# A change to a kernel

A Trainium2 kernel in raw Bass. Each change is traced through the code before it is run; then its result is given, and at the end why.

## The inputs

From the reference program:

~~~python
D_MODEL = 1024
BATCH = 1
SEQ = 2048
DEPTH = 1
DEC_BATCH = 8
DEC_SEQ = 1
PAST_LEN = 16384
PAGE_SIZE = 128
HEAD_DIM = 128
RET_HEADS = 4
RET_W = RET_HEADS * HEAD_DIM
MLA_HEADS = 4
MLA_NOPE = 128
MLA_ROPE = 64
MLA_V = 128
MLA_W = MLA_HEADS * MLA_V
Q_LORA = 384
KV_LORA = 256
MEM_HEADS = 4
MEM_W = MEM_HEADS * HEAD_DIM
N_MEM = 256
D_MIX = RET_W + MLA_W + MEM_W
RET_CHUNK = 128
Q_BLOCK = 128
ROPE_BASE = 10000.0
EPS = 1e-6
MLA_SCALE = (MLA_NOPE + MLA_ROPE) ** -0.5
MEM_SCALE = HEAD_DIM ** -0.5
IN_SIZES = (RET_W, RET_W, RET_W, Q_LORA, KV_LORA, MLA_ROPE, MEM_W, D_MIX)
D_IN = RET_W * 3 + Q_LORA + KV_LORA + MLA_ROPE + MEM_W + D_MIX
kernel_name = 'hybrid_retention_mla_memory_step'
_drawn_inputs = setup_inputs
def setup_inputs(seed: int = 0) -> dict:
    key = jax.random.key(seed)
    ks = jax.random.split(key, 24)
    f32 = jnp.float32
    N_PAGES = PAST_LEN // PAGE_SIZE
    n_used = DEC_BATCH * N_PAGES
    N_PHYS = n_used + n_used // 4
    nrm = lambda k, shape, scale: jax.random.normal(k, shape, f32) * scale
    gain = lambda k, shape: 1.0 + 0.02 * jax.random.normal(k, shape, f32)
    perm = jax.random.permutation(ks[6], N_PHYS)
    page_table = perm[:n_used].reshape(DEC_BATCH, N_PAGES).astype(jnp.int32)
    return {
        'x_prompt': nrm(ks[0], (BATCH, SEQ, D_MODEL), 1.0),
        'x_sample': nrm(ks[1], (DEC_BATCH, DEC_SEQ, D_MODEL), 1.0),
        'mem_prompt': nrm(ks[2], (BATCH, N_MEM, D_MODEL), 1.0),
        'cache_ckv': nrm(ks[3], (DEPTH, N_PHYS, PAGE_SIZE, KV_LORA), 1.0),
        'cache_kpe': nrm(ks[4], (DEPTH, N_PHYS, PAGE_SIZE, MLA_ROPE), 1.0),
        'page_table': page_table,
        'state_ret': nrm(ks[5], (DEPTH, DEC_BATCH, RET_HEADS, HEAD_DIM, HEAD_DIM), 0.1),
        'cache_mem_k': nrm(ks[7], (DEPTH, DEC_BATCH, N_MEM, MEM_HEADS, HEAD_DIM), 1.0),
        'cache_mem_v': nrm(ks[8], (DEPTH, DEC_BATCH, N_MEM, MEM_HEADS, HEAD_DIM), 1.0),
        'norm_g': gain(ks[9], (DEPTH, D_MODEL)),
        'w_in': nrm(ks[10], (DEPTH, D_MODEL, D_IN), D_MODEL ** -0.5),
        'ret_gn_g': gain(ks[11], (DEPTH, RET_W)),
        'mla_qnorm_g': gain(ks[12], (DEPTH, Q_LORA)),
        'w_uq': nrm(ks[13], (DEPTH, Q_LORA, MLA_HEADS, MLA_NOPE + MLA_ROPE), Q_LORA ** -0.5),
        'w_uk': nrm(ks[14], (DEPTH, KV_LORA, MLA_HEADS, MLA_NOPE), KV_LORA ** -0.5),
        'mla_kvnorm_g': gain(ks[15], (DEPTH, KV_LORA)),
        'w_uv': nrm(ks[16], (DEPTH, KV_LORA, MLA_HEADS, MLA_V), KV_LORA ** -0.5),
        'mem_norm_g': gain(ks[17], (DEPTH, D_MODEL)),
        'w_mem_kv': nrm(ks[18], (DEPTH, D_MODEL, 2 * MEM_W), D_MODEL ** -0.5),
        'w_out': nrm(ks[19], (DEPTH, D_MIX, D_MODEL), D_MIX ** -0.5),
        'final_norm_g': gain(ks[20], (D_MODEL,)),
    }
def setup_inputs(seed=0):
    import zlib
    import numpy as np
    out = dict(_drawn_inputs(seed))
    spreads = {}
    factors = {'cache_ckv': 8.0,
     'cache_kpe': 8.0,
     'ret_gn_g': 71.991,
     'mla_qnorm_g': 8.0,
     'mla_kvnorm_g': 8.994,
     'mem_norm_g': 23.714,
     'final_norm_g': 25.174,
     'cache_mem_k': 7.934,
     'cache_mem_v': 6.682}
    for name, (base, spread) in spreads.items():
        noise = np.random.default_rng([zlib.crc32(name.encode()), seed]).standard_normal(out[name].shape)
        drawn = base * np.exp(spread * noise) if base else spread * noise
        out[name] = __import__('jax').numpy.asarray(drawn.astype(out[name].dtype))
    for name, factor in factors.items():
        out[name] = (out[name] * factor).astype(out[name].dtype)
    return out
~~~

## The kernel

This version passes the check below. Parts that the changes do not touch are left out, as marked.

~~~python
from contextlib import ExitStack
import numpy as np
import concourse.bass as bass
from concourse import mybir
F32 = mybir.dt.float32
F32R = mybir.dt.float32r
I32 = mybir.dt.int32
ALU = mybir.AluOpType
ACT = mybir.ActivationFunctionType
AX_X = mybir.AxisListType.X
RMAX = bass.bass_isa.ReduceOp.max
P = 128
D = 1024
# ... lines 14 to 17 left out
HEADS = 4
# ... lines 19 to 28 left out
KD = D // P
BLOCKS = SEQ // P
# ... lines 31 to 36 left out
        self.at = base
    def up(self, n=1):
        self.at = self.at + n
        return self.at
class Room:
    def __init__(self, nc, ctx, tag):
        self.nc, self.ctx, self.tag, self.sems = nc, ctx, tag, []
# ... lines 44 to 48 left out
    def sem(self, name):
        self.sems.append(self.nc.alloc_semaphore(f"{self.tag}_{name}"))
        return self.sems[-1]
# ... lines 52 to 73 left out
SW = 2 * P
QUAD = 4
# ... lines 76 to 81 left out
EARLY = MEM_TILES + KEY_TILES
HALF = KD // 2
# ... lines 84 to 108 left out
def project(nc, t):
    with ExitStack() as ctx:
# ... lines 111 to 113 left out
        raw = r.sb("raw", [P, 2, KD, SW])
        wh = [r.sb("wh0", [P, KD, SW], F32R)]
        wl = [r.sb("wl0", [P, KD, SW], F32R)]
# ... lines 117 to 122 left out
        with ExitStack() as early:
            def first(name, shape, dt=F32):
                return early.enter_context(nc.sbuf_tensor(f"pn_{name}", shape, dt))
# ... lines 126 to 149 left out
        w_in = [r.sem(f"w_in{j}") for j in range(2)]
# ... lines 151 to 163 left out
        with nc.Block() as block:
# ... lines 165 to 182 left out
            def _(sp):
# ... lines 184 to 198 left out
                sp.dma_start(gain[:, :], t["mem_norm_g"].to_broadcast([P, D])).then_inc(gain_in, 16)
# ... lines 200 to 203 left out
                sp.dma_start(gain[:, :], t["norm_g"].to_broadcast([P, D])).then_inc(gain_in, 16)
# ... lines 205 to 259 left out
            def stage_free(eng, n):
                at = (n - EARLY) // 2
                if at >= 2:
                    eng.wait_ge(st_out[at % 2], 16 * (at // 2))
# ... lines 264 to 271 left out
            def _(act):
# ... lines 273 to 278 left out
                def high_part(b):
                    for half in range(1 if b == SAMPLE else 2):
# ... lines 281 to 283 left out
                        if b == SAMPLE:
                            act.copy(xsT[:, :, :].rearrange("p k b -> p (k b)"), ps_t[:, h % 2, 0, 0:KD * DEC]).then_inc(xs_ok, 1)
                        elif b < 2:
                            act.copy(xmT[:, chunk, b * P:(b + 1) * P], ps_t[:, h % 2, :, :]).then_inc(xm_ok, 1)
                        else:
                            act.copy(xh[:, chunk, (b - 2) * P:(b - 1) * P], ps_t[:, h % 2, :, :]).then_inc(hi_ok, 1)
                def early_tile(n):
                    act.wait_ge(mm_ok, n + 1)
                    to, w = early_target(n)
                    act.copy(to, ps[:, n % QUAD, 0:w]).then_inc(ev_act, 1)
                def split(s):
                    w = STRIPES[s][2]
                    act.wait_ge(w_in[s % 2], 16 * (MEM_STRIPES // 2 + s // 2 + 1))
# ... lines 297 to 301 left out
                    act.copy(wh[s % 2][:, :, 0:w], raw[:, s % 2, :, 0:w]).then_inc(w_hi, 1)
# ... lines 303 to 349 left out
            def _(dve):
# ... lines 351 to 361 left out
                def scale(q, u):
                    w = of_pair(q)[0]
                    at = x[0:w, (2 * q + u) % 4, :]
                    dve.scalar_tensor_tensor(at, at, stat[0:w, q % 2, 1, u:u + 1], gain[0:w, :], ALU.mult, ALU.mult).then_inc(xn_ok, 1)
# ... lines 366 to 369 left out
                def low_part(b):
                    for half in range(2):
                        h = 2 * (b - 2) + half
                        at = slice(half * HALF, (half + 1) * HALF), slice((b - 2) * P, (b - 1) * P)
                        dve.wait_ge(hi_ok, h + 1)
                        dve.tensor_tensor(xl[:, at[0], at[1]], ps_t[:, h % 2, :, :], xh[:, at[0], at[1]], ALU.subtract).then_inc(lo_ok, 1)
# ... lines 376 to 379 left out
                def split(s):
                    w = STRIPES[s][2]
                    dve.wait_ge(w_hi, s + 1)
                    dve.tensor_tensor(wl[s % 2][:, :, 0:w], raw[:, s % 2, :, 0:w], wh[s % 2][:, :, 0:w], ALU.subtract).then_inc(w_lo, 1)
                def rotate(n):
# ... lines 385 to 395 left out
                    for a in range(2):
                        last = dve.tensor_tensor(by_sin[:, :, a * half:(a + 1) * half], z[:, :, 1 - a, :],
# ... lines 398 to 456 left out
            def _(pe):
                def turn(b):
                    pe.wait_ge(xn_ok, b + 1)
                    for half in range(1 if b == SAMPLE else 2):
# ... lines 461 to 463 left out
                        elif h >= 6:
                            pe.wait_ge(lo_ok, h - 5)
# ... lines 466 to 469 left out
                        else:
                            for k in range(HALF):
                                at = (half * HALF + k) * P
# ... lines 473 to 477 left out
                def memory_tile(n):
# ... lines 479 to 481 left out
                    pe.wait_ge(w_in[m % 2], 16 * (m // 2 + 1))
# ... lines 483 to 509 left out
                def sample_rows(s, u):
                    w = STRIPES[s][2]
                    if u == rows_at(s)[0]:
# ... lines 513 to 517 left out
                        for k in range(KD):
                            at = k % QUAD * 32
# ... lines 520 to 540 left out
                for u in range(BLOCKS):
                    pe.wait_ge(lo_ok, 2 * (u + 1))
# ... lines 543 to 555 left out
        self.sem = sem
    def start(self, eng):
        eng.sem_inc(self.sem, 2)
    def of(self, b, ago=0):
# ... lines 560 to 568 left out
def prepare_plan():
    tiles = [("turn", 0, k) for k in TURNS_OF[0:2]]
# ... lines 571 to 574 left out
                tiles = tiles + [("turn", 0, k) for k in TURNS_OF[2:]]
            if i + 1 < BATCHES and 0 <= m - TURN_AFTER < len(TURNS_OF):
                tiles.append(("turn", i + 1, TURNS_OF[m - TURN_AFTER]))
    act, dve, at = Count(), Count(), Count(-1)
# ... lines 579 to 590 left out
        elif k in ("pe0", "pe1"):
# ... lines 592 to 595 left out
        elif k in ("pe0s", "pe1s"):
# ... lines 597 to 606 left out
class Begin:
    def __init__(self, nc, ctx, early):
        def sb(to, name, shape, dt=F32R):
# ... lines 610 to 613 left out
        self.arrived = nc.alloc_semaphore("begin_arrived")
def prompt_latent_prepare(nc, t, begin):
    with ExitStack() as ctx:
# ... lines 617 to 646 left out
        (zk_in, rot0_in, gk_in, gq_in, ident_in, k_in, v_in, q_in, chain, sq_ok, ckv_ok, kp_ok, normed, mm_ok, act_ok, dve_ok, w_hi, w_lo, r_ok, kp_out) = [
            r.sem(n) for n in ("zk_in rot0_in gk_in gq_in ident_in k_in v_in q_in chain sq_ok ckv_ok kp_ok normed mm_ok act_ok dve_ok w_hi w_lo r_ok "
# ... lines 649 to 654 left out
        index = {x: g for g, x in enumerate(tiles)}
# ... lines 656 to 662 left out
        with nc.Block() as block:
# ... lines 664 to 700 left out
            def _(pool):
# ... lines 702 to 705 left out
                def load_turned(i):
                    if i >= 2:
                        pool.wait_ge(dve_ok, free[index["prod", i - 2, "pe1s"]][1])
# ... lines 709 to 738 left out
            def _(act):
# ... lines 740 to 747 left out
                def high_part(g):
# ... lines 749 to 753 left out
                    if k in ("pe0s", "pe1s"):
                        act.wait_ge(r_ok, 2 * i + int(k[2]) + 1)
                        act.copy(st[:, stage[g] % STAGES, 0, :], turned[:, :]).then_inc(act_ok, 1)
                        return
                    act.wait_ge(mm_ok, g + 1)
                    if k == "kp":
                        if i >= 2:
                            act.wait_ge(kp_out, 16 * (i - 1))
                        act.copy(kpT[:, i % 2, :], ps[:, g % BANKS, :]).then_inc(act_ok, 1)
                    elif what == "turn":
                        if i >= 2:
                            act.wait_ge(mm_ok, index["prod", i - 2, "pe1s"] + 1)
                        act.copy(xT[:, i % 2, 0, part(k), :], ps[:, g % BANKS, :]).then_inc(act_ok, 1)
                    else:
                        act.copy(st[:, stage[g] % STAGES, 0, :], ps[:, g % BANKS, :]).then_inc(act_ok, 1)
# ... lines 769 to 771 left out
                act.copy(w_k[:, 0, :, :], raw_k[:, :, :]).then_inc(w_hi, 1)
                act.wait_ge(v_in, 16)
                act.copy(w_v[:, 0, :, :], raw_v[:, :, :]).then_inc(w_hi, 1)
                for g, (what, i, k) in enumerate(tiles):
# ... lines 776 to 779 left out
                    if i == 0 and k == "cq2":
                        act.wait_ge(q_in, 16)
                        act.copy(w_n[:, 0, :, :, :], raw_q[:, :, :, 0:HD]).then_inc(w_hi, 1)
                    if what == "prod" and i == 0 and k == "v1":
# ... lines 784 to 786 left out
                        last.then_inc(w_hi, 1)
            @block.vector
            def _(dve):
# ... lines 790 to 802 left out
                def norm(i, n):
                    j = i % 2
                    if n == 0:
                        if i >= 1:
                            dve.wait_ge(mm_ok, index["turn", i - 1, "cq2"] + 1)
# ... lines 808 to 810 left out
                        for x in range(BATCH4):
                            last = dve.scalar_tensor_tensor(ckvn[:, j, x, :], zc[:, j, x, QL:QL + KVL], stat[:, 1, 1, x:x + 1],
                                                            gains[:, QL:], ALU.mult, ALU.mult)
                        last.then_inc(ckv_ok, 1)
                    elif n == 1:
# ... lines 816 to 822 left out
                        dve.tensor_tensor(k_parts[:, :, 1, :], kpe[:, j, :, :], k_parts[:, :, 0, :], ALU.subtract).then_inc(kp_ok, 1)
                    else:
                        dve.wait_ge(gq_in, 16)
                        for x in range((n - 2) * 2, (n - 1) * 2):
                            last = dve.scalar_tensor_tensor(cqn[:, x, :], zc[:, j, x, 0:QL], stat[:, 1, 0, x:x + 1], gains[:, 0:QL],
# ... lines 828 to 830 left out
                def weights(n):
                    dve.wait_ge(w_hi, n + 1)
                    if n == 0:
                        dve.tensor_tensor(w_k[:, 1, :, :], raw_k[:, :, :], w_k[:, 0, :, :], ALU.subtract).then_inc(w_lo, 1)
                    elif n == 1:
                        dve.tensor_tensor(w_v[:, 1, :, :], raw_v[:, :, :], w_v[:, 0, :, :], ALU.subtract).then_inc(w_lo, 1)
                    elif n == 2:
                        dve.tensor_tensor(w_n[:, 1, :, :, :], raw_q[:, :, :, 0:HD], w_n[:, 0, :, :, :], ALU.subtract).then_inc(w_lo, 1)
                    else:
                        dve.tensor_tensor(w_p[:, 1, 0, :, :, :], raw_q[:, :, :, HD:], w_p[:, 0, 0, :, :, :], ALU.subtract)
                        for _, here, there in halves:
                            last = dve.tensor_tensor(w_p[:, 1, 1, :, :, here], raw_q[:, :, :, HD + there.start:HD + there.stop],
                                                     w_p[:, 0, 1, :, :, here], ALU.subtract)
                        last.then_inc(w_lo, 1)
                def low_part(g):
# ... lines 846 to 854 left out
                    if k in ("pe0s", "pe1s"):
# ... lines 856 to 861 left out
                        dve.tensor_tensor(st[:, o, 1, :], turned[:, :], st[:, o, 0, :], ALU.subtract).then_inc(dve_ok, 1)
                        return
                    dve.wait_ge(act_ok, high[g])
                    if what == "turn":
                        dve.tensor_tensor(xT[:, i % 2, 1, part(k), :], bank, xT[:, i % 2, 0, part(k), :], ALU.subtract).then_inc(dve_ok, 1)
                    else:
                        o = stage[g] % STAGES
                        dve.tensor_tensor(st[:, o, 1, :], bank, st[:, o, 0, :], ALU.subtract).then_inc(dve_ok, 1)
# ... lines 870 to 891 left out
            def _(pe):
                THREE = ((0, 0), (1, 0), (0, 1))
                def turn(g):
# ... lines 895 to 911 left out
                def product(g):
                    _, i, k = tiles[g]
                    j = i % 2
                    if k == "k0":
                        pe.wait_ge(dve_ok, low[index["turn", i, "ckv1"]])
# ... lines 917 to 919 left out
                    if k == "q0":
                        pe.wait_ge(dve_ok, low[index["turn", i, "cq2"]])
# ... lines 922 to 928 left out
                    steps = [(c, a, b) for c in chunks for a, b in THREE]
                    for c, a, b in steps:
                        first, last = (c, a, b) == steps[0], (c, a, b) == steps[-1]
                        if k[0] == "k":
                            mm = pe.matmul(out, w_k[:, a, c, head], xT[:, j, b, 3 + c, :], start=first, stop=last)
                        elif k[0] == "v":
                            mm = pe.matmul(out, xT[:, j, b, 3 + c, head], w_v[:, a, c, :], start=first, stop=last)
                        elif k[0] == "q":
# ... lines 937 to 941 left out
                for g, (what, i, k) in enumerate(tiles):
# ... lines 943 to 945 left out
                    if what == "turn":
                        turn(g)
# ... lines 948 to 950 left out
AHEAD = 2
ROWS = AHEAD + 1
RING = 4
PAIR = 2 * P
PAIRS_Q = BLOCKS // 2
class Ahead:
    def __init__(self, nc, ctx):
        def sb(name, shape, dt=F32R):
            return ctx.enter_context(nc.sbuf_tensor(f"ahead_{name}", shape, dt))
        self.raw = [sb(f"raw{c}", [P, 2, D], F32) for c in range(3)]
        self.wh, self.wl = [sb(n, [P, 2, D]) for n in ("wh", "wl")]
        self.cat, self.gate = [sb(n, [P, JC, P], F32) for n in ("cat", "gate")]
        self.ch, self.cl = [sb(n, [P, JC, P]) for n in ("ch", "cl")]
# ... lines 964 to 970 stand in the diff
    with ExitStack() as ctx:
        r = Room(nc, ctx, "la")
        r.sems.append(begin.arrived)
        def of_head(name, b, j):
            return (early if b == 0 else ctx).enter_context(nc.sbuf_tensor(f"la_{name}{b}_{j}", [P, 2, WIDE], F32R))
# ... lines 976 to 979 left out
        ahead = Ahead(nc, last)
        assert AHEAD_COLS == 4 * 2 * SEQ
        for name, of in (("keys", keys), ("query", query), ("q_rot", q_rot), ("value", value)):
# ... lines 983 to 991 left out
        cat = r.sb("cat", [P, 2, PAIR])
        ps_s = r.ps("ps_s", [P, 3, 512])
        ps_p = r.ps("ps_p", [P, RING, 512])
        ps_o = r.ps("ps_o", [P, 512])
        consts, chain, s_ps, s_ok, bias_ok, exp_ok, row_ok, pT_ps, ph_ok, pl_ok, pv_ps, cat_ok = [r.sem(n) for n in (
            "consts chain s_ps s_ok bias_ok exp_ok row_ok pT_ps ph_ok pl_ok pv_ps cat_ok").split()]
# ... lines 998 to 1004 stand in the diff
            return [(c, min(CHUNK, n - c)) for c in range(0, n, CHUNK)]
        first_chunk, first_group = [[0, 0]], [0]
        for u in range(len(units)):
            mid = first_chunk[u][0] + len(chunks(u, 0))
            first_chunk[u][1] = mid
            first_chunk.append([mid + len(chunks(u, 1)), 0])
            first_group.append(first_group[-1] + units[u][1] + 1)
        steps = [(u, g) for u, (_, p) in enumerate(units) for g in range(0, p + 1, 2)]
        def width(u, g):
            return 2 * PAIR - P if g == units[u][1] else 2 * PAIR
        def groups(u, g):
            return range(g, min(g + 2, units[u][1] + 1))
        def score_items(u):
            return [("score", u, (q, n)) for q in range(2) for n in range(len(chunks(u, q)))] if u < len(units) else []
        def with_ends(items, nexts):
            for n, (what, u, (q, c)) in enumerate(items):
                yield (what, u, (q, c))
                if c == len(chunks(u, q)) - 1:
                    yield ("exp", u, q)
                if n % 2 == 1 and nexts:
                    yield nexts.pop(0)
            yield from nexts
        def order():
            for u in range(AHEAD):
                yield from with_ends(score_items(u), [])
            for q in range(2):
                yield ("norm", 0, q)
            yield ("turn",) + steps[0]
# ... lines 1033 to 1051 stand in the diff
                sp.dma_start(causal[:, :], t["c_causal"]).then_inc(consts, 16)
                for u, (h, p) in enumerate(units):
                    sp.wait_ge(cat_ok, u + 1)
                    sp.dma_start(t["s_cat"][2 * p:2 * p + 2, :, W3 + h * P:W3 + (h + 1) * P].rearrange("x p q -> p x q"),
                                 cat[:, u % 2, :].rearrange("p (x q) -> p x q", x=2)).then_inc(cat_out[u % 2], 16)
                    if u == LAST:
                        sp.wait_ge(pv_ps, first_group[LAST])
                        for c in range(3):
                            sp.dma_start(ahead.raw[c][:, :, :], w_rows[:, 2 * c:2 * c + 2, :]).then_inc(ahead.w_in[c], 16)
                        sp.dma_start(gate0, t["s_zt"][W3:, 0:P].rearrange("(j p) q -> p j q", p=P)).then_inc(ahead.gate_in, 16)
# ... lines 1062 to 1069 stand in the diff
                    b = h % 2
                    if h >= 2:
                        pool.wait_ge(pv_ps, first_group[(h - 1) * PAIRS_Q])
                    for j in range(BATCHES):
                        cols = slice(j * WIDE, (j + 1) * WIDE)
# ... lines 1075 to 1085 left out
            def _(dve):
                link = linker(dve, chain)
                def score(u, q, n):
                    s, at = u % ROWS, first_chunk[u][q]
# ... lines 1090 to 1092 left out
                    dve.wait_ge(s_ps, at + n + 1)
                    m = causal[:, 8 * P - w * P:] if n == len(chunks(u, q)) - 1 else causal[:, 0:w * P]
                    dve.tensor_tensor_reduce(out=row[:, s, q, c * P:(c + w) * P], in0=ps_s[:, (at + n) % 3, 0:w * P],
# ... lines 1096 to 1102 left out
                def normalise(u, q):
                    s = u % ROWS
                    n = (2 * units[u][1] + q + 1) * P
# ... lines 1106 to 1108 left out
                def low_part(u, g):
# ... lines 1110 to 1112 left out
                    dve.tensor_tensor(pl[:, n % RING, 0:w], ps_p[:, n % RING, 0:w], ph[:, n % RING, 0:w], ALU.subtract).then_inc(pl_ok, 1)
                dve.wait_ge(consts, 16)
                for what, u, n in order():
                    if what == "score":
                        score(u, *n)
                    elif what == "exp":
# ... lines 1119 to 1139 stand in the diff
                def exp(u, q):
                    s = u % ROWS
                    n = (2 * units[u][1] + q + 1) * P
                    act.wait_ge(bias_ok, 2 * u + q + 1)
                    act.activation(row[:, s, q, 0:n], row[:, s, q, 0:n], ACT.Exp, bias=soft[:, s, q, 1:2], scale=MLA_SCALE,
                                   accum_out=soft[:, s, q, 2:3]).then_inc(exp_ok, 1)
                def high_part(u, g):
                    n = first_group[u] + g
                    w = width(u, g)
                    act.wait_ge(pT_ps, n + 1)
                    if n >= RING:
                        act.wait_ge(pv_ps, n - RING + 1)
                    act.copy(ph[:, n % RING, 0:w], ps_p[:, n % RING, 0:w]).then_inc(ph_ok, 1)
# ... lines 1153 to 1170 stand in the diff
                            act.wait_ge(cat_out[u % 2], 16 * (u // 2))
                        act.copy(cat[:, u % 2, :], ps_o[:, 0:PAIR]).then_inc(cat_ok, 1)
            @block.tensor
            def _(pe):
                arrived = set()
                def score(u, q, n):
                    h, p = units[u]
# ... lines 1178 to 1191 left out
                    at = first_chunk[u][q] + n
                    if at >= 3:
                        pe.wait_ge(s_ok, at - 2)
                    out, of = ps_s[:, at % 3, 0:w * P], slice(0, w * P)
# ... lines 1196 to 1201 left out
                def turn(u, g):
                    h, p = units[u]
# ... lines 1204 to 1208 left out
                    at = 0
                    for x in range(2):
                        for q in range(1 if x == 1 and g == p else 0, 2):
                            of = row[:, u % ROWS, q, (2 * g + x) * P:(2 * g + x + 1) * P]
                            mm = pe.transpose(ps_p[:, n % RING, at:at + P], of, ident[:, :])
                            at = at + P
                    mm.then_inc(pT_ps, 1)
                def values(u, g):
                    h, p = units[u]
# ... lines 1218 to 1246 left out
def merge(nc, t, ahead, ident):
    with ExitStack() as ctx:
        r = Room(nc, ctx, "mg")
        r.sems.extend(ahead.sems)
        wh = r.sb("wh", [P, JC - 2, D], F32R)
        wl = r.sb("wl", [P, JC - 2, D], F32R)
# ... lines 1253 to 1255 left out
        cat = [ahead.cat, r.sb("cat1", [P, JC, P])]
        gate = [ahead.gate, r.sb("gate1", [P, JC, P])]
        silu = r.sb("silu", [P, JC, P])
        gated = r.sb("gated", [P, JC, P])
        ch = [ahead.ch, r.sb("ch1", [P, JC, P], F32R)]
        cl = [ahead.cl, r.sb("cl1", [P, JC, P], F32R)]
        h = r.sb("h", [P, D])
        stat = r.sb("stat", [P, 4])
        s_cat = r.sb("s_cat", [P, JC, DEC])
        s_silu = r.sb("s_silu", [P, JC, DEC])
        s_stat = r.sb("s_stat", [DEC, 4])
        ps = r.ps("ps", [P, 2, D])
        ps_g = r.ps("ps_g", [P, JC, DEC])
        ps_s = r.ps("ps_s", [P, 512])
        ps_f = r.ps("ps_f", [DEC, D])
        (consts, w_ok, chain, s_in, s_gate_ps, s_silu_ok, s_gated_ok, s_clear, s_mm, s_rows_ok, s_ps, s_chain, s_y_ok,
         s_out) = [r.sem(n) for n in ("consts w_ok chain s_in s_gate_ps s_silu_ok s_gated_ok s_clear s_mm s_rows_ok s_ps "
                                      "s_chain s_y_ok s_out").split()]
        w_in = ahead.w_in + [r.sem(f"w_in{c}") for c in range(3, JC // 2)]
# ... lines 1275 to 1277 left out
        w_hi = r.sem("w_hi")
        silu_ok, gated_ok, hi_ok, lo_ok, y_ps, h_ok, y_ok = [
            Mark(r.sem(n)) for n in "silu_ok gated_ok hi_ok lo_ok y_ps h_ok y_ok".split()]
        flat = "p j q -> p (j q)"
        y, x = ahead.raw[1], ahead.raw[2]
        raw = [ahead.raw[0][:, :, :], y[:, :, :], x[:, :, :], wraw[:, 0, :, :], wraw[:, 1, :, :], ahead.raw[0][:, :, :]]
        s_x, s_y, s_rows = wraw[0:DEC, 0, 0, :], wraw[0:DEC, 0, 1, :], wraw[:, 1, 0, 0:512]
        s_gate = cat[1][0:DEC, :, :].rearrange(flat)
# ... lines 1286 to 1288 left out
        SAMPLE_AT = {4: (0, 1), 6: (2,), 8: (3,), 10: (4,), JC: (5,)}
        with nc.Block() as block:
            @block.sync
            def _(sp):
# ... lines 1293 to 1297 left out
                def load(b, i, j):
                    sp.wait_ge(gated_ok.sem, gated_ok.of(b, 2))
                    sp.dma_start(gate[j][:, :, :], t["s_zt"][W3:, bass.ds(b * P, P)].rearrange("(j p) q -> p j q", p=P))\
                      .then_inc(b_in[j], 16)
                    sp.dma_start(cat[j][:, :, :].rearrange(flat), t["s_cat"][bass.ds(b, 1), :, :].rearrange("a p n -> (a p) n"))\
# ... lines 1303 to 1306 left out
                def store(b, i, j):
                    sp.wait_ge(y_ok.sem, y_ok.of(b))
                    sp.dma_start(y_rows[bass.ds(b * P, P), :], y[:, j, :]).then_inc(y_out[j], 16)
                for c in (3, 4):
                    sp.dma_start(raw[c], w_rows[:, 2 * c:2 * c + 2, :]).then_inc(w_in[c], 16)
# ... lines 1312 to 1319 stand in the diff
                sp.wait_ge(s_mm, 3)
                load_x(0, 0)
                load_x(1, 1)
                sp.wait_ge(w_ok, 3)
                sp.wait_ge(s_mm, 4)
# ... lines 1325 to 1337 left out
            def views(j):
                return [a.rearrange(flat) for a in (cat[j][:, :, :], gate[j][:, :, :], silu[:, :, :], gated[:, :, :],
                                                    ch[j][:, :, :], cl[j][:, :, :])]
            @block.vector
            def _(dve):
                for m in (gated_ok, lo_ok, h_ok, y_ok):
                    m.start(dve)
                STEPS = 2 + 11
                def features(b, i, j):
                    c, g, e, gt, hi, lo = views(j)
                    dve.wait_ge(silu_ok.sem, silu_ok.of(b))
                    dve.wait_ge(lo_ok.sem, lo_ok.of(b, 1))
                    dve.tensor_tensor(gt, c, e, ALU.mult).then_inc(gated_ok.sem, 1)
                    dve.wait_ge(hi_ok.sem, hi_ok.of(b))
                    dve.tensor_tensor(lo, gt, hi, ALU.subtract).then_inc(lo_ok.sem, 1)
                def low_weights(c):
                    dve.wait_ge(w_hi, c)
                    dve.tensor_tensor(wl[:, 2 * c - 2:2 * c, :], raw[c], wh[:, 2 * c - 2:2 * c, :], ALU.subtract).then_inc(w_ok, 1)
                def norm(link, w, of, to, st):
                    link(dve.tensor_tensor_reduce(out=to, in0=of, in1=of, scale=1.0, scalar=0.0, op0=ALU.mult, op1=ALU.add,
                                                  accum_out=st[0:w, 0:1]))
                    link(dve.tensor_scalar(st[0:w, 1:2], st[0:w, 0:1], 1.0 / D, EPS, ALU.mult, ALU.add))
# ... lines 1360 to 1371 left out
                    dve.wait_ge(y_out[j], (i + 1) * 16)
                    norm(link, P, h[:, :], y[:, j, :], stat).then_inc(y_ok.sem, 1)
                def sample_rows():
                    link = linker(dve, s_chain)
                    dve.wait_ge(s_ps, 1)
# ... lines 1377 to 1383 stand in the diff
                    low_weights(c)
                    if c == 1:
                        dve.wait_ge(s_in, 32)
                        dve.wait_ge(s_silu_ok, 1)
                        dve.tensor_tensor(s_silu[:, :, :], s_cat[:, :, :], s_silu[:, :, :], ALU.mult).then_inc(s_gated_ok, 1)
                dve.wait_ge(consts, 48)
                dve.wait_ge(w_ok, JC // 2 - 1)
                dve.wait_ge(s_mm, JC // 2)
# ... lines 1392 to 1401 left out
            def _(act):
                for m in (silu_ok, hi_ok):
                    m.start(act)
                def body(b, i, j):
                    c, g, e, gt, hi, lo = views(j)
                    act.wait_ge(b_in[j], (i + 1) * 32)
                    act.wait_ge(gated_ok.sem, gated_ok.of(b, 1))
                    act.activation(e, g, ACT.Silu).then_inc(silu_ok.sem, 1)
# ... lines 1410 to 1416 stand in the diff
                    act.wait_ge(w_in[c], 16)
                    act.copy(wh[:, 2 * c - 2:2 * c, :], raw[c]).then_inc(w_hi, 1)
                    if c == 1:
                        act.wait_ge(s_gate_ps, 1)
                        act.activation(s_silu[:, :, :], ps_g[:, :, :], ACT.Silu).then_inc(s_silu_ok, 1)
                body(1, 0, 1)
                act.wait_ge(s_mm, JC // 2)
                act.wait_ge(w_ok, 4)
                act.copy(s_rows, ps_s[:, :]).then_inc(s_rows_ok, 1)
# ... lines 1426 to 1429 left out
            def _(pe):
                y_ps.start(pe)
                def sample_gate():
                    pe.wait_ge(s_in, 32)
                    for c in range(JC):
                        mm = pe.transpose(ps_g[:, c, :], s_gate[:, c * P:(c + 1) * P], ident[0:DEC, 0:DEC])
                    mm.then_inc(s_gate_ps, 1)
                def sample(pair):
                    pe.wait_ge(w_in[pair], 16)
# ... lines 1439 to 1441 left out
                    for x in range(2):
                        for n in range(2):
                            part = (2 * x + n) * QR
                            mm = pe.matmul(ps_s[part:part + DEC, :], s_silu[:, 2 * pair + x, :], raw[pair][:, x, n * 512:(n + 1) * 512],
                                           start=(pair == 0), stop=(pair == JC // 2 - 1))
                    mm.then_inc(s_mm, 1)
                def body(b, i, j, first=False):
                    pe.wait_ge(lo_ok.sem, lo_ok.of(b))
                    pe.wait_ge(h_ok.sem, h_ok.of(b, 2))
                    for c in range(JC):
                        if first and c % 2 == 0:
                            if c == 2:
# ... lines 1454 to 1460 stand in the diff
                                mm = pe.matmul(ps[:, j, n * 512:(n + 1) * 512], a[:, c, :], wt[:, n * 512:(n + 1) * 512],
                                               start=(c == 0 and a is ch[j] and wt is high), stop=(c == JC - 1 and a is cl[j]))
                    mm.then_inc(y_ps.sem, 1)
                    if first:
                        for pair in SAMPLE_AT[JC]:
# ... lines 1466 to 1476 left out
GP = 16
# ... lines 1478 to 1484 left out
SETS = DEC // QUADS
# ... lines 1486 to 1492 left out
def gather(pool, t, index, g, nat, kp, sem):
    where = bass.IndirectOffsetOnAxis(ap=index[:, g:g + 1], axis=0)
# ... lines 1495 to 1498 left out
def sample_attention_and_retention(nc, t, keep):
    with ExitStack() as ctx:
        r = Room(nc, ctx, "sa")
        index, q32, ident, pull, low = keep.index, keep.q32, keep.ident, keep.pull, keep.low
        fold = r.sb("fold", [P, SETS, DEC * HEADS])
        acc = r.sb("acc", [P, SETS, VW])
        r.sems.append(keep.rows_in)
# ... lines 1506 to 1518 left out
        weight = r.sb("weight", [P, SETS])
# ... lines 1520 to 1574 left out
        with nc.Block() as block:
# ... lines 1576 to 1629 left out
            def _(dve):
# ... lines 1631 to 1634 left out
                def turn(g, n):
# ... lines 1636 to 1682 left out
                def new_state(b):
                    dve.wait_ge(out_ps, b + 1)
                    dve.wait_ge(st_ps, b + 1)
                    for h in range(HEADS):
                        last = dve.scalar_tensor_tensor(state[:, h, :], state[:, h, :], S_DEC[h], bank_b[:, h, :], ALU.mult, ALU.add)
# ... lines 1688 to 1729 left out
                dve.tensor_tensor(below[:, :, :], lowest[:, :].unsqueeze(1).to_broadcast([SETS, QUADS, QR]),
                                  lowT.rearrange("u (j n) -> u j n", j=QUADS), ALU.subtract).then_inc(fin_dve, 1)
# ... lines 1732 to 1744 left out
            def _(act):
                def exp(g):
# ... lines 1747 to 1761 left out
                def queries(b):
# ... lines 1763 to 1765 left out
                    act.copy(qT[:, :, :], bank_a[:, :, :]).then_inc(qT_ok, 1)
                def keys(b):
# ... lines 1768 to 1770 left out
                    act.copy(kT[:, :, :], bank_b[:, :, :]).then_inc(kT_ok, 1)
# ... lines 1772 to 1792 left out
                def memory_out(b):
# ... lines 1794 to 1796 left out
                    act.copy(cat_m[:, :, :], bank_a[:, :, :]).then_inc(cat_m_ok, 1)
# ... lines 1798 to 1985 left out
class Keep:
    def __init__(self, nc, ctx):
        def sb(name, shape, dt=F32):
            return ctx.enter_context(nc.sbuf_tensor(f"keep_{name}", shape, dt))
        self.index = sb("index", [P, STEPS], I32)
# ... lines 1991 to 1996 left out
        self.rows_in = nc.alloc_semaphore("keep_rows_in")
def sample_prepare(nc, t, keep):
    with ExitStack() as ctx:
        r = Room(nc, ctx, "sp")
        index, q32, ident, low0 = keep.index, keep.q32, keep.ident, keep.low[:, 0, :]
# ... lines 2002 to 2053 left out
        steps = r.sb("steps", [GP, P])
# ... lines 2055 to 2066 left out
        with nc.Block() as block:
# ... lines 2068 to 2128 left out
            def _(dve):
                link = linker(dve, chain)
                def rotate(x, h, d, c, s, out_view):
                    half = d // 2
                    for a in range(2):
                        lo, hi = slice(a * half, (a + 1) * half), slice((1 - a) * half, (2 - a) * half)
                        dve.tensor_tensor(cos[:, 0:h, lo], x[:, :, lo], c[:, lo].unsqueeze(1).to_broadcast([DEC, h, half]), ALU.mult)
                        last = dve.tensor_tensor(sin[:, 0:h, lo], x[:, :, hi], s[:, lo].unsqueeze(1).to_broadcast([DEC, h, half]),
# ... lines 2137 to 2139 left out
                def new_state(b):
                    dve.wait_ge(outer_ps, b + 1)
                    for h in range(HEADS):
                        last = dve.scalar_tensor_tensor(state[:, b, h, :], state[:, b, h, :], G[h],
# ... lines 2144 to 2187 left out
                for s in range(3):
                    last = dve.tensor_tensor(prod[:, s, :, :], q4[:, s, :, :],
# ... lines 2190 to 2465 left out
def build(nc, arrays):
# ... lines 2467 to 2474 left out
    with ExitStack() as ctx, ExitStack() as last, ExitStack() as early:
        begin = Begin(nc, ctx, early)
        prompt_latent_prepare(nc, t, begin)
        ahead = prompt_latent_attention(nc, t, begin, early, last)
# ... lines 2479 to 2488 left out
~~~

## The check

Each version is built for the chip and then run in the instruction-level simulator with its race detector on. The run must end, and the outputs must be finite and agree with the reference within bounds. A version can fail by a data race, a semaphore race, a deadlock, NaN or inf, wrong values, a read of memory that it has not written, or a refusal by the build. The simulator fills memory that was never written with NaN and refuses most reads of bytes that still belong to an earlier tile.

## Change 1, to the kernel above

~~~diff
--- before.py
+++ after.py
@@ -964,7 +964,8 @@
         self.w_in = [nc.alloc_semaphore(f"ahead_w_in{c}") for c in range(3)]
         self.gate_in, self.cat_in, self.w_hi, self.w_ok, self.silu_ok, self.gated_ok, self.hi_ok, self.lo_ok = [
             nc.alloc_semaphore(f"ahead_{n}") for n in "gate_in cat_in w_hi w_ok silu_ok gated_ok hi_ok lo_ok".split()]
-        self.sems = self.w_in + [self.gate_in, self.cat_in, self.w_hi, self.w_ok, self.silu_ok, self.gated_ok, self.hi_ok, self.lo_ok]
+        self.cat_out = [nc.alloc_semaphore(f"ahead_cat_out{j}") for j in range(2)]
+        self.sems = self.w_in + self.cat_out + [self.gate_in, self.cat_in, self.w_hi, self.w_ok, self.silu_ok, self.gated_ok, self.hi_ok, self.lo_ok]
 JC = MIX // P
 AHEAD_COLS = 5 * 2 * D + 4 * MIX
 def prompt_latent_attention(nc, t, begin, early, last):
@@ -998,7 +999,7 @@
         kp_in = [r.sem(f"kp_in{j}") for j in range(BATCHES)]
         in_ = [[r.sem(f"in{b}_{j}") for j in range(BATCHES)] for b in range(2)]
         v_in = [[r.sem(f"v_in{b}_{j}") for j in range(BATCHES)] for b in range(2)]
-        cat_out = [r.sem(f"cat_out{j}") for j in range(2)]
+        cat_out = ahead.cat_out
         units = [(h, p) for h in range(HEADS) for p in range(PAIRS_Q)]
         def chunks(u, q):
             n = 2 * units[u][1] + q + 1
@@ -1033,19 +1034,33 @@
             for k, (u, g) in enumerate(steps):
                 last = k + 1 == len(steps) or steps[k + 1][0] != u
                 nexts = [("norm", u + 1, q) for q in range(2)] if g == 0 and u + 1 < len(units) else []
+                turns = [("turn",) + steps[k + 1]] if k + 1 < len(steps) else []
                 if g == 0 and last:
                     yield from nexts
-                    nexts = []
-                if k + 1 < len(steps):
-                    yield ("turn",) + steps[k + 1]
-                if g == 0:
-                    yield from with_ends(score_items(u + AHEAD), nexts)
+                    items = list(with_ends(score_items(u + AHEAD), []))
+                    at = items.index(("exp", u + AHEAD, 0))
+                    yield from items[:at] + turns + items[at:]
+                else:
+                    yield from turns
+                    if g == 0:
+                        yield from with_ends(score_items(u + AHEAD), nexts)
                 yield ("values", u, g)
                 if last:
                     yield ("cat", u, 0)
         LAST = (HEADS - 1) * PAIRS_Q
         w_rows = t["w_out"].rearrange("a (j p) n -> p (a j) n", p=P)
         gate0 = ahead.gate[:, :, :]
+        U = len(units)
+        W_HIGH = [(U - 5, 2), (U - 5, 4), (U - 4, 0), (U - 4, 2)]
+        W_LOW = [(U - 5, 4), (U - 4, 0), (U - 4, 2), (U - 4, 4)]
+        SILU = [(U - 3, 2), (U - 3, 4), (U - 2, 0)]
+        GATED = [(U - 2, 0), (U - 2, 2), (U - 2, 4)]
+        CAT_HIGH = [(U - 2, 4), (U - 2, 6), (U - 1, 0)]
+        CAT_LOW = [(U - 2, 6), (U - 1, 0), (U - 1, 2)]
+        def weight(of, x):
+            return of[:, x // 2, x % 2 * (D // 2):(x % 2 + 1) * (D // 2)]
+        def third(of, x):
+            return of[:, x * (JC // 3):(x + 1) * (JC // 3), :]
         with nc.Block() as block:
             @block.sync
             def _(sp):
@@ -1062,8 +1077,6 @@
                     if u == LAST + 1:
                         sp.wait_ge(cat_out[LAST % 2], 16 * (LAST // 2 + 1))
                         sp.dma_start(ahead.cat[:, :, :].rearrange("p j q -> p (j q)"), t["s_cat"][0, :, :]).then_inc(ahead.cat_in, 16)
-                for j in range(2):
-                    sp.wait_ge(cat_out[j], 16 * len(units) // 2)
             @block.gpsimd
             def _(pool):
                 for h in range(HEADS):
@@ -1119,21 +1132,25 @@
                         bias(u, n)
                     elif what == "norm":
                         normalise(u, n)
-                        if (u, n) == (len(units) - 4, 1):
-                            dve.wait_ge(ahead.w_hi, 1)
-                            dve.tensor_tensor(ahead.wl[:, :, :], ahead.raw[0][:, :, :], ahead.wh[:, :, :], ALU.subtract)\
-                               .then_inc(ahead.w_ok, 1)
-                        elif (u, n) == (len(units) - 1, 1):
-                            dve.wait_ge(ahead.cat_in, 16)
-                            dve.wait_ge(ahead.silu_ok, 1)
-                            dve.tensor_tensor(ahead.cat[:, :, :], ahead.cat[:, :, :], gate0, ALU.mult).then_inc(ahead.gated_ok, 1)
                     elif what == "turn":
                         for g in groups(u, n):
                             low_part(u, g)
-                        if (u, n) == (len(units) - 1, 4):
-                            dve.wait_ge(ahead.hi_ok, 1)
-                            dve.wait_ge(ahead.gated_ok, 1)
-                            dve.tensor_tensor(ahead.cl[:, :, :], ahead.cat[:, :, :], ahead.ch[:, :, :], ALU.subtract)\
+                        if (u, n) in W_LOW:
+                            x = W_LOW.index((u, n))
+                            dve.wait_ge(ahead.w_hi, x + 1)
+                            dve.tensor_tensor(weight(ahead.wl, x), weight(ahead.raw[0], x), weight(ahead.wh, x), ALU.subtract)\
+                               .then_inc(ahead.w_ok, 1)
+                        if (u, n) in GATED:
+                            x = GATED.index((u, n))
+                            dve.wait_ge(ahead.cat_in, 16)
+                            dve.wait_ge(ahead.silu_ok, x + 1)
+                            dve.tensor_tensor(third(ahead.cat, x), third(ahead.cat, x), third(ahead.gate, x), ALU.mult)\
+                               .then_inc(ahead.gated_ok, 1)
+                        if (u, n) in CAT_LOW:
+                            x = CAT_LOW.index((u, n))
+                            dve.wait_ge(ahead.hi_ok, x + 1)
+                            dve.wait_ge(ahead.gated_ok, x + 1)
+                            dve.tensor_tensor(third(ahead.cl, x), third(ahead.cat, x), third(ahead.ch, x), ALU.subtract)\
                                .then_inc(ahead.lo_ok, 1)
             @block.scalar
             def _(act):
@@ -1153,18 +1170,21 @@
                 for what, u, n in order():
                     if what == "exp":
                         exp(u, n)
-                        if (u, n) == (len(units) - 1, 1):
-                            act.wait_ge(ahead.gate_in, 16)
-                            act.activation(gate0, gate0, ACT.Silu).then_inc(ahead.silu_ok, 1)
                     elif what == "turn":
                         for g in groups(u, n):
                             high_part(u, g)
-                        if (u, n) == (len(units) - 5, 2):
+                        if (u, n) in W_HIGH:
+                            x = W_HIGH.index((u, n))
                             act.wait_ge(ahead.w_in[0], 16)
-                            act.copy(ahead.wh[:, :, :], ahead.raw[0][:, :, :]).then_inc(ahead.w_hi, 1)
-                        elif (u, n) == (len(units) - 1, 2):
-                            act.wait_ge(ahead.gated_ok, 1)
-                            act.copy(ahead.ch[:, :, :], ahead.cat[:, :, :]).then_inc(ahead.hi_ok, 1)
+                            act.copy(weight(ahead.wh, x), weight(ahead.raw[0], x)).then_inc(ahead.w_hi, 1)
+                        if (u, n) in SILU:
+                            x = SILU.index((u, n))
+                            act.wait_ge(ahead.gate_in, 16)
+                            act.activation(third(ahead.gate, x), third(ahead.gate, x), ACT.Silu).then_inc(ahead.silu_ok, 1)
+                        if (u, n) in CAT_HIGH:
+                            x = CAT_HIGH.index((u, n))
+                            act.wait_ge(ahead.gated_ok, x + 1)
+                            act.copy(third(ahead.ch, x), third(ahead.cat, x)).then_inc(ahead.hi_ok, 1)
                     elif what == "cat":
                         act.wait_ge(pv_ps, first_group[u + 1])
                         if u >= 2:
@@ -1312,8 +1332,10 @@
                 sp.dma_start(parts[:, :, :].rearrange("p n b -> p (n b)"), t["c_parts"][:, 0:2 * DEC]).then_inc(consts, 16)
                 sp.dma_start(gain[:, :], t["final_norm_g"].unsqueeze(0).to_broadcast([P, D])).then_inc(consts, 16)
                 sp.wait_ge(s_gate_ps, 1)
+                for j in range(2):
+                    sp.wait_ge(ahead.cat_out[j], 16 * HEADS * PAIRS_Q // 2)
                 load(1, 0, 1)
-                sp.wait_ge(ahead.w_ok, 1)
+                sp.wait_ge(ahead.w_ok, 4)
                 sp.wait_ge(s_mm, 1)
                 sp.dma_start(raw[5], w_rows[:, 10:12, :]).then_inc(w_in[5], 16)
                 sp.wait_ge(w_ok, 2)
@@ -1377,7 +1399,7 @@
                     link(dve.tensor_tensor(s_x, ps_f[:, :], s_x, ALU.add))
                     norm(link, DEC, s_x, s_y, s_stat).then_inc(s_y_ok, 1)
                 dve.memset(ps_s[:, :], 0.0).then_inc(s_clear, 1)
-                dve.wait_ge(ahead.lo_ok, 1)
+                dve.wait_ge(ahead.lo_ok, 3)
                 dve.sem_inc(gated_ok.sem, 1)
                 dve.sem_inc(lo_ok.sem, 1)
                 for c in range(1, JC // 2):
@@ -1410,7 +1432,7 @@
                     act.wait_ge(gated_ok.sem, gated_ok.of(b))
                     act.wait_ge(y_ps.sem, y_ps.of(b, 2))
                     act.copy(hi, gt).then_inc(hi_ok.sem, 1)
-                act.wait_ge(ahead.hi_ok, 1)
+                act.wait_ge(ahead.hi_ok, 3)
                 act.sem_inc(silu_ok.sem, 1)
                 act.sem_inc(hi_ok.sem, 1)
                 for c in range(1, JC // 2):
@@ -1454,7 +1476,7 @@
                                 sample_gate()
                             for pair in SAMPLE_AT.get(c, ()):
                                 sample(pair)
-                            pe.wait_ge(ahead.w_ok if c == 0 else w_ok, max(c // 2, 1))
+                            pe.wait_ge(*((ahead.w_ok, 4) if c == 0 else (w_ok, c // 2)))
                         high, low = (ahead.wh[:, c, :], ahead.wl[:, c, :]) if c < 2 else (wh[:, c - 2, :], wl[:, c - 2, :])
                         for a, wt in ((ch[j], high), (ch[j], low), (cl[j], high)):
                             for n in range(2):
~~~

### Trace

1. The diff, hunk by hunk.
 - `Ahead`: adds two semaphores `ahead_cat_out0/1` and puts them in `self.sems`.
 - `cat_out` in the attention function becomes `ahead.cat_out`.
 - `order()`: for a unit whose only step is g == 0, the next "turn" moves between the score items; other units keep the old order.
 - New lists `W_HIGH`, `W_LOW`, `SILU`, `GATED`, `CAT_HIGH`, `CAT_LOW`, with helpers `weight` (quarters of a [P, 2, D] buffer) and `third` (thirds of a [P, JC, P] buffer).
 - The sync queue's final wait on `cat_out` leaves attention and goes to `merge`, before `load(1, 0, 1)`.
 - Vector: `ahead.wl`, `ahead.cat`, `ahead.cl` are written in pieces after "turn" items.
 - Scalar: `ahead.wh`, `ahead.gate`, `ahead.ch` are written in pieces after "turn" items.
 - `merge`: `ahead.w_ok` is awaited at 4, `lo_ok` and `hi_ok` at 3, and the first matmul waits for `ahead.w_ok` at 4.

2. Constants. The left-out SEQ follows from `assert AHEAD_COLS == 4 * 2 * SEQ` with `AHEAD_COLS = 5 * 2 * D + 4 * MIX`. D is 1024. MIX is D_MIX = 1536, so JC = 12, which agrees with the six pairs in `SAMPLE_AT`. The sum is 10240 + 6144 = 16384, so SEQ = 2048. `BLOCKS = SEQ // P` is 16, `PAIRS_Q` is 8, and `units` has 4 * 8 = 32 entries with u = 8h + p. Hence U = 32 and LAST = 24.

3. `cat_out` semaphores. Each store increments `cat_out[u % 2]` by 16. There are 16 units per parity, so the final value is 256. The moved wait is `16 * HEADS * PAIRS_Q // 2` = 16 * 4 * 8 // 2 = 256. The value agrees. The scalar wait `16 * (u // 2)` for u = 31 is 240, still the earlier store of that parity. The names are listed in `ahead.sems`, which `merge` takes into its room. `load(1, 0, 1)` reads `s_cat` row block 1, and the moved wait precedes it on the same queue. This closes.

4. The new order. Units with p = 0 or p = 1 have the single step g = 0, namely u = 0, 1, 8, 9, 16, 17, 24, 25. Is `items.index(("exp", u + AHEAD, 0))` always defined? The largest is u + 2 = 27, below 32, and `with_ends` yields that exp after the last q = 0 score. For u = 0, the norms of unit 1 are yielded first, then the q = 0 scores of unit 2, then `("turn", 1, 0)`, then the rest. The turn reads row slot 1 % 3, normalised just before; the scores write slot 2. For u = 25 the scores go to slot 27 % 3 = 0, last used by unit 24, while the turn reads slot 26 % 3 = 2. The vector, scalar and tensor engines walk the same generator. No cycle appears.

5. Do the steps named in the new lists exist? `steps` is `for g in range(0, p + 1, 2)`.
 - u = 27: p = 3, g in range(0, 4, 2) = 0, 2.
 - u = 28: p = 4, g = 0, 2, 4.
 - u = 29: p = 5, g = 0, 2, 4.
 - u = 30: p = 6, g = 0, 2, 4, 6.
 - u = 31: p = 7, g = 0, 2, 4, 6.
 `SILU` = (29,2), (29,4), (30,0): present. `GATED` = (30,0), (30,2), (30,4): present. `CAT_HIGH` = (30,4), (30,6), (31,0): present. `CAT_LOW` = (30,6), (31,0), (31,2): present. `W_HIGH` = (27,2), (27,4), (28,0), (28,2) and `W_LOW` = (27,4), (28,0), (28,2), (28,4): (27,4) is not a step. `order()` yields a "turn" only from `steps[0]` and `steps[k + 1]`, so `("turn", 27, 4)` is never yielded.

6. Follow the weight pieces. Scalar:
 - (27,2): x = 0, copies `wh[:, 0, 0:512]`, `w_hi` = 1.
 - (27,4): absent, so x = 1, `wh[:, 0, 512:1024]`, is never copied.
 - (28,0): x = 2, copies `wh[:, 1, 0:512]`, `w_hi` = 2.
 - (28,2): x = 3, copies `wh[:, 1, 512:1024]`, `w_hi` = 3.
 Vector:
 - (27,4): absent, so x = 0 of `wl` is never written.
 - (28,0): x = 1, `dve.wait_ge(ahead.w_hi, x + 1)` waits for 2. Scalar's copy at (28,0) meets it, though it wrote piece 2. The subtract then reads `weight(ahead.wh, 1)`, which nothing has written.
 - (28,2): x = 2 waits for 3, which is met.
 - (28,4): x = 3 waits for 4, and `w_hi` stops at 3.

7. Is another writer of `wh[:, 0, 512:1024]` possible? The old whole copy `act.copy(ahead.wh[:, :, :], ...)` is removed, and `merge` only reads `ahead.wh` for c < 2. The printed lines hold no other write. What do the bytes hold? The assertion makes the Ahead columns equal to the four b = 0 head buffers of 2 * SEQ columns each, which suggests that Ahead takes over that space after its use by heads 0 and 2; the allocation lines are left out. Either way the bytes were never written under the name `ahead_wh`: they are an earlier tile's or untouched.

8. Which comes first, that read or the hang? Scalar at (28,0) does not wait on the vector side for the weight pieces, so `w_hi` = 2 is reached, and the vector queue then executes the x = 1 subtract. The wait for `w_hi` >= 4 is at (28,4), two turn steps later on the same queue; the Trainium skill's PSUM page states that the VectorE queue is strict FIFO. So the bad read precedes the wait that can never be met.

9. Remaining places. The helpers are in bounds: `weight` covers x = 0..3 in columns of 512, and `third` covers 4 of the 12 chunks. Scalar writes gate thirds with `gate_in` awaited; vector waits `silu_ok` at x + 1 and `cat_in` at 16; `CAT_HIGH` waits `gated_ok` at x + 1. At (30,4) vector finishes `GATED` x = 2 while scalar needs only `gated_ok` >= 1, so no cycle arises. The `merge` thresholds 3 match three pieces. The threshold 4 for `ahead.w_ok` could never be met: pieces 1 and 2 raise it to 2 only. These lie after the read.

10. Weighing. The moved turn and the moved `cat_out` wait close. The list entry (27,4) is certain to be skipped on every schedule. The first consequence is the vector subtract at (28,0) reading the second quarter of `ahead.wh`, unwritten and probably still an earlier tile's bytes. The second is the vector wait for `w_hi` >= 4 at (28,4), a hang for a run that survives the read. The forecast is a refused read of memory not written under that name, with a hang as the next possibility.

Verdict before the run: it reads memory that it has not written, or goes out of bounds (chance of passing: 2 in 100).

### Result

The version read memory that it had not written, or went out of bounds.

~~~text
RuntimeError: Attempt to read data for sbuf tensor ahead_wh (id: 189) accessed memory that's potentially conflicting with
  - la_query0_1 (line 976, 
~~~

## Trying a fix

Steps 5 and 6 found it: `(U - 5, 4)` is no step, so the `ahead_wh` quarter read by vector was never copied, and `la_query0_1` still owns its bytes. The message is cut after line 976. Both weight lists need four existing steps, each high before its low.

~~~diff
--- before.py
+++ after.py
@@ -1052,6 +1052,6 @@
         gate0 = ahead.gate[:, :, :]
         U = len(units)
-        W_HIGH = [(U - 5, 2), (U - 5, 4), (U - 4, 0), (U - 4, 2)]
-        W_LOW = [(U - 5, 4), (U - 4, 0), (U - 4, 2), (U - 4, 4)]
+        W_HIGH = [(U - 5, 0), (U - 5, 2), (U - 4, 0), (U - 4, 2)]
+        W_LOW = [(U - 5, 2), (U - 4, 0), (U - 4, 2), (U - 4, 4)]
         SILU = [(U - 3, 2), (U - 3, 4), (U - 2, 0)]
         GATED = [(U - 2, 0), (U - 2, 2), (U - 2, 4)]
~~~

All eight entries now name yielded turns, so `w_hi` and `ahead.w_ok` both reach 4 and every quarter is copied before it is subtracted. The first copy moves to (27, 0), still behind `w_in[0]`, whose load waits for head 2's last values. The remaining risk is the moved `cat_out` wait: `merge` may reuse the attention's `cat` bytes while the last stores read them, which depends on left-out allocations. Passing is more likely. Chance of passing: 82 in 100.

The patched version passed the check.

The run confirms that naming yielded turns in both weight lists removes the refused read and lets the counts reach 4; the patched version was not run on a chip. The patch cures the fault. It adds no wait and keeps the copying in pieces, the moved turn and the moved `cat_out` wait. The remark that `merge` may reuse the bytes of `cat` rests on left-out allocations; this run reported no such conflict, which proves nothing beyond this layout.

## Why change 1 failed

The rule comes from the code: a list entry acts only if `order()` yields it, and `ahead.w_hi` counts copies without telling which piece was copied. Before the change one whole copy, placed at an existing turn, met vector's one wait for 1, so no piece could be missing. A chip would be harmed too (not run): vector's wait at (28, 4) is never met.

The trace in hindsight. Steps 5 and 6 hold: step 5 decided the case by listing the steps of unit 27, and step 6 counted the copies.

Step 7 inferred from an assertion, with the allocation lines left out, that `Ahead` takes over the b = 0 head buffers. The message bears this out for `ahead_wh`.

The second fault, the hang of steps 6 and 8, was not reached by the first run. The patched version does not have it: its four copies and four subtracts meet the waits for 4, also in `merge`.

To carry over. When work is attached to schedule points by a literal list, check every entry against the generator that yields those points. A skipped entry is dropped silently, and a counting semaphore then lets a later piece satisfy the wait meant for the missing one.
